# A change to a kernel

A Trainium2 kernel in raw Bass. Each change is traced through the code before it is run; then its result is given, and at the end why.

## The inputs

From the reference program:

~~~python
D_MODEL = 1024
BATCH = 1
SEQ = 256
DEPTH = 2
DEC_BATCH = 1
DEC_SEQ = 256
PAST_LEN = 128
HEAD_DIM = 64
N_Q_HEADS = 8
N_KV_HEADS = 2
Q_PER_KV = N_Q_HEADS // N_KV_HEADS
ATTN_WIDTH = N_Q_HEADS * HEAD_DIM
KV_WIDTH = N_KV_HEADS * HEAD_DIM
WINDOW = 128
ATTN_BLOCK = 128
KEY_SPAN = ATTN_BLOCK + 2 * WINDOW
ROPE_THETA = 10000.0
SSD_HEADS = 16
SSD_HEAD_DIM = 64
SSD_WIDTH = SSD_HEADS * SSD_HEAD_DIM
SSD_GROUPS = 2
SSD_HEADS_PER_GROUP = SSD_HEADS // SSD_GROUPS
SSD_STATE = 128
SSD_CONV = 5
SSD_CHUNK = 128
XBC_WIDTH = SSD_WIDTH + 2 * SSD_GROUPS * SSD_STATE
MIX_WIDTH = ATTN_WIDTH + SSD_WIDTH
IN_PROJ_WIDTH = ATTN_WIDTH + 2 * KV_WIDTH + SSD_WIDTH + XBC_WIDTH + 2 * SSD_HEADS
D_FF = 2816
FFN_CONV = 3
DEEPNORM_ALPHA = (2 * DEPTH) ** 0.25
DEEPNORM_BETA = (8 * DEPTH) ** -0.25
EPS = 1e-5
MASK_VALUE = -1e30
kernel_name = "hymba_style_bidir_ssd_swa_encoder"
_drawn_inputs = setup_inputs
def setup_inputs(seed: int = 0) -> dict:
    key = jax.random.key(seed)
    ks = jax.random.split(key, 24)
    f32 = jnp.float32
    nrm = lambda k, shape: jax.random.normal(k, shape, dtype=f32)
    dt0 = jnp.exp(jax.random.uniform(ks[9], (DEPTH, 2, SSD_HEADS), dtype=f32,
                                     minval=math.log(1e-3), maxval=math.log(1e-1)))
    return {
        "x_prompt": nrm(ks[0], (BATCH, SEQ, D_MODEL)),
        "x_sample": nrm(ks[1], (DEC_BATCH, DEC_SEQ, D_MODEL)),
        "ln_in_g": 1.0 + 0.02 * nrm(ks[2], (D_MODEL,)),
        "ln_in_b": 0.02 * nrm(ks[3], (D_MODEL,)),
        "w_in": nrm(ks[4], (DEPTH, D_MODEL, IN_PROJ_WIDTH)) * D_MODEL ** -0.5,
        "attn_sink": 0.5 * nrm(ks[5], (DEPTH, N_Q_HEADS)),
        "ssd_conv_w": nrm(ks[6], (DEPTH, SSD_CONV, XBC_WIDTH)) * SSD_CONV ** -0.5,
        "ssd_conv_b": 0.02 * nrm(ks[7], (DEPTH, XBC_WIDTH)),
        "ssd_a_log": jnp.log(jax.random.uniform(ks[8], (DEPTH, 2, SSD_HEADS), dtype=f32, minval=1.0, maxval=16.0)),
        "ssd_dt_bias": dt0 + jnp.log(-jnp.expm1(-dt0)),
        "ssd_d": 1.0 + 0.02 * nrm(ks[10], (DEPTH, SSD_HEADS)),
        "ssd_norm_g": 1.0 + 0.02 * nrm(ks[11], (DEPTH, SSD_WIDTH)),
        "w_out": nrm(ks[12], (DEPTH, MIX_WIDTH, D_MODEL)) * (MIX_WIDTH ** -0.5 * DEEPNORM_BETA),
        "ln1_g": 1.0 + 0.02 * nrm(ks[13], (DEPTH, D_MODEL)),
        "ln1_b": 0.02 * nrm(ks[14], (DEPTH, D_MODEL)),
        "w_up": nrm(ks[15], (DEPTH, D_MODEL, 2 * D_FF)) * D_MODEL ** -0.5,
        "ffn_conv_w": nrm(ks[16], (DEPTH, FFN_CONV, D_FF)) * FFN_CONV ** -0.5,
        "ffn_conv_b": 0.02 * nrm(ks[17], (DEPTH, D_FF)),
        "w_down": nrm(ks[18], (DEPTH, D_FF, D_MODEL)) * (D_FF ** -0.5 * DEEPNORM_BETA),
        "ln2_g": 1.0 + 0.02 * nrm(ks[19], (DEPTH, D_MODEL)),
        "ln2_b": 0.02 * nrm(ks[20], (DEPTH, D_MODEL)),
    }
def setup_inputs(seed=0):
    import zlib
    import numpy as np
    out = dict(_drawn_inputs(seed))
    spreads = {}
    factors = {'attn_sink': 8.0,
     'ssd_conv_b': 4.431,
     'ssd_d': 8.0,
     'ssd_norm_g': 6.741,
     'ffn_conv_b': 8.0}
    for name, (base, spread) in spreads.items():
        noise = np.random.default_rng([zlib.crc32(name.encode()), seed]).standard_normal(out[name].shape)
        drawn = base * np.exp(spread * noise) if base else spread * noise
        out[name] = __import__('jax').numpy.asarray(drawn.astype(out[name].dtype))
    for name, factor in factors.items():
        out[name] = (out[name] * factor).astype(out[name].dtype)
    return out
~~~

## The kernel

This version passes the check below. Parts that the changes do not touch are left out, as marked.

~~~python
from contextlib import ExitStack
import numpy as np
import concourse.bass as bass
from concourse import mybir
F32 = mybir.dt.float32
F32R = mybir.dt.float32r
ALU = mybir.AluOpType
ACT = mybir.ActivationFunctionType
AX_X = mybir.AxisListType.X
P = 128
DEPTH, D_MODEL, SEQ, NSEQ = 2, 1024, 256, 2
TOK = NSEQ * SEQ
BLK = 128
NBLK = TOK // BLK
HEAD = 64
QPK = 4
SSD_HEADS, SSD_WIDTH, STATE = 16, 1024, 128
HPG = 8
D_FF = 2816
CT = D_MODEL // P
FT = D_FF // P
ALPHA = (2 * DEPTH) ** 0.25
EPS = 1e-5
MASK = -1e30
SCALE = HEAD ** -0.5
U_DT = 0
U_K, U_V, U_Q = 1, 2, 3
U_CONV = 7
N_CONV = 12
U_Z = U_CONV + N_CONV
U_OUT = 27
N_OUT = 12
U_UP = U_OUT + N_OUT
U_DOWN = U_UP + 2 * FT
UNITS = U_DOWN + FT
RING = 5
AHEAD = RING - 1
LAST = 3
PM = {}
PF = {}
def _columns(table, widths):
    at = 0
    for name, w in widths:
        table[name] = (at, at + w)
        at += w
    return at
PM_W = _columns(PM, [("conv_w", N_CONV * 5), ("conv_b", N_CONV), ("norm_g", CT), ("sink", 8),
                     ("a_log", 32), ("dt_bias", 32), ("d_col", CT)])
PF_W = _columns(PF, [("conv_w", FT * 3), ("conv_b", FT), ("ln1_g", CT), ("ln1_b", CT),
                     ("ln2_g", CT), ("ln2_b", CT)])
CN = {}
CN_W = _columns(CN, [("ident", P), ("eps", 1), ("ln_g", CT), ("ln_b", CT), ("upper", P), ("lower", P), ("after", P),
                     ("before", P), ("cos", SEQ), ("sin", SEQ),
                     ("delta", HPG), ("neg_low", 1), ("is_a", 1), ("is_b", 1), ("a_of", 2), ("b_of", 2), ("cap", P)])
PAIRS = [(g, t) for g in range(2) for t in range(NBLK)]
PRODS = [(i, kind) for i in range(len(PAIRS)) for kind in ("fwd", "bwd", "off")]
CN_HEAD = CN["upper"][0]
ATTN = [(t, m) for t in range(NBLK) for m in range(2)]
A0 = 8
TOP = float(np.finfo(np.float32).max)
def mixer_schedule():
    steps = []
    for n in range(U_OUT):
# ... lines 64 to 69 left out
        if n == 1:
            steps += [("DTT", 0), ("SP", 0)]
        if n == 3:
            steps += [("AA", 0), ("AO", 0), ("SM", 0)]
        if n - 1 == U_V:
            steps += [("VT", 0)]
        if n == U_K:
# ... lines 77 to 79 left out
        a = n - 19
        if a >= 1:
            steps += [("SF", a), ("SE", 3 * a + 2)]
        steps += [("SH" if a >= 0 else "S", n + AHEAD)]
        if 0 <= i < 8:
            steps += [("AX", i)]
        steps += [("F", n)]
        if 0 <= i < 8:
            steps += [("AD", i), ("AN", i)]
        if n == 15:
# ... lines 90 to 102 left out
            steps += [("SILU", n - U_CONV)]
            if n - U_CONV >= 4:
                steps += [("XS", n - U_CONV)]
        if n == 17:
            steps += [("SB", 0), ("SE", 0), ("SC", 0)]
        elif n == 18:
            steps += [("SE", 1), ("SF", 0), ("SE", 2)]
        elif a >= 0:
# ... lines 111 to 114 left out
            steps += [("SW", a), ("SO", a)]
            if a < 7:
                steps += [("SC", a + 1), ("SE", 3 * a + 4)]
            steps += [("SL", n + AHEAD)]
            if a >= 1:
                steps += [("SY", a - 1)]
        if n == 23:
# ... lines 122 to 136 left out
SCHED = mixer_schedule()
FIRST_BANK = 2
PAIR_BANK = (2, 0, 4, 6)
TP_BANKS = ((2, 3, 0, 1), (4, 5, 6, 7))
NORMS = 2 * DEPTH + 1
def unit_bank(n):
    return FIRST_BANK + n if n < 2 else n % 2
def trunk(nc, x_in, units, pm_d, pf_d, cn_d, gb_d, h_d, y_d):
    ctx = ExitStack()
    with ctx:
        def sb(name, shape, dt=F32):
            return ctx.enter_context(nc.sbuf_tensor(name, shape, dt))
        def sem(name):
            return ctx.enter_context(nc.semaphore(name))
        STEP = 2048
# ... lines 152 to 157 left out
        KB = 1024
        ARENA_KB = 106
        arena_h = sb("arena_h", [P, CT * TOK])
        arena = sb("arena", [P, ARENA_KB * KB // 4])
        base_h = nc.sbuf_base - ARENA_KB * KB - CT * TOK * 4
# ... lines 163 to 165 left out
        st = sb("st", [P, NBLK, 4])
# ... lines 167 to 176 left out
        def at(name, kb, shape, dtype=F32, start=None):
            return nc.alloc_sbuf_tensor_at(name, shape, dtype, offset=(base if start is None else start) + int(kb * KB))
        hb = at("hb", 0, [P, NBLK, D_MODEL], start=base_h)
# ... lines 180 to 184 left out
        off_w = at("off_w", 16, [P, 2, NBLK, P], F32R)
# ... lines 186 to 199 left out
        heads = [at(f"heads{t}", kb, [P, HPG, P], F32R) for t, kb in enumerate((20, 24, 34, 38))]
        sp = at("sp", 90, [P, 8, 128])
# ... lines 202 to 210 left out
        hfm = at("hfm", 94, [P, CT, SEQ])
        gb = at("gb", 94, [P, 2, D_MODEL])
        junk = at("junk", 102, [P, D_MODEL])
        y1 = at("y1", 88, [P, D_MODEL])
        std = at("std", 92, [P, TOK])
        uhi = at("uhi", 0, [P, FT, TOK], F32R)
        ulo = at("ulo", 44, [P, FT, TOK], F32R)
# ... lines 218 to 220 left out
        ps = ctx.enter_context(nc.psum_tensor("ps", [P, 8, 512], F32))
        def f(view):
            return view.bitcast(F32)
        def cst(name, lo=0, hi=None):
            a, b = CN[name]
            return cn[:, a + lo:(b if hi is None else a + hi)]
        def pmc(name, lo=0, hi=None):
            a, b = PM[name]
            return pm[:, a + lo:(b if hi is None else a + hi)]
        ident = cst("ident")
        cn_head, cn_loaded, avg_set = sem("cn_head"), sem("cn_loaded"), sem("avg_set")
        x_loaded = [sem(f"x_loaded{t}") for t in range(NBLK)]
        pm_loaded, pf_loaded = sem("pm_loaded"), sem("pf_loaded")
        raw_loaded = [sem(f"raw_loaded{k}") for k in range(RING)]
        unit_hi, unit_split, unit_used = sem("unit_hi"), sem("unit_split"), sem("unit_used")
        y_stored = sem("y_stored")
        link = sem("dve_link")
        dt_copied, dt_abs, dt_exp = sem("dt_copied"), sem("dt_abs"), sem("dt_exp")
        dtx_done, la_done, dt_floor = sem("dtx_done"), sem("la_done"), sem("dt_floor")
        dt_log, ln_done = sem("dt_log"), sem("ln_done")
        own_high, off_high, own_split, off_split = sem("own_high"), sem("off_high"), sem("own_split"), sem("off_split")
        cum_done, own_done, off_done, heads_done = sem("cum_done"), sem("own_done"), sem("off_done"), sem("heads_done")
        ln_zeroed = sem("ln_zeroed")
# ... lines 244 to 257 left out
        acc_done, ln_sum, ln_mu, ln_var = sem("acc_done"), sem("ln_sum"), sem("ln_mu"), sem("ln_var")
        ln_std, ln_rstd, ln_normed = sem("ln_std"), sem("ln_rstd"), sem("ln_normed")
        ln_table, ln_half = sem("ln_table"), sem("ln_half")
        tp_full, fm_even, fm_odd, ln_hi = sem("tp_full"), sem("fm_even"), sem("fm_odd"), sem("ln_hi")
        h_spilled, h_loaded, gb_loaded, affined = sem("h_spilled"), sem("h_loaded"), sem("gb_loaded"), sem("affined")
        y_scaled, y_ready = sem("y_scaled"), sem("y_ready")
        h_low, h_lows = sem("h_low"), sem("h_lows")
        glu_center, glu_taps, glu_silu = sem("glu_center"), sem("glu_taps"), sem("glu_silu")
        glu_done, glu_hi, glu_ready = sem("glu_done"), sem("glu_hi"), sem("glu_ready")
        aux_use, y_use = {}, {}
        aux_free, y_free = [], []
        aux_counted, y_counted = {}, {}
        def take(use, free, counted, key, releases, counts=True):
            use[key] = len(free)
            free.append(releases)
            if counts:
                counted[key] = len(counted) + 1
        n_t = 0
        for what, i in SCHED:
# ... lines 277 to 300 left out
        AUX_N, Y_N = len(aux_counted), len(y_counted)
        def aux_bank(key):
            return 6 + aux_use[key] % 2
        def y_bank(key):
            return 4 + y_use[key] % 2
        def wait_aux_free(eng, L, key):
            n = aux_use[key] - 2
            if n >= 0:
                for s, per, count in aux_free[n]:
                    eng.wait_ge(s, L * per + count)
        def wait_y_free(eng, L, key):
            n = y_use[key] - 2
            if n >= 0:
                for s, per, count in y_free[n]:
                    eng.wait_ge(s, L * per + count)
        def wait_aux_full(eng, L, key):
            eng.wait_ge(aux_full, L * AUX_N + aux_counted[key])
        def wait_y_full(eng, L, key):
            eng.wait_ge(y_full, L * Y_N + y_counted[key])
        def unit(L, n):
            return L * UNITS + n
        def wait_high_low(eng, idx, s, j):
            if j == 0:
                eng.wait_ge(h_low, idx * NSEQ + s + 1)
            else:
                eng.wait_ge(h_lows, (idx * NSEQ + s) * 3 + j)
        def transposed(s, c):
            return ps[:, TP_BANKS[s][c // 2], (c % 2) * SEQ:(c % 2 + 1) * SEQ]
        def pair_of(x, s, j):
            return x[:, 2 * j:2 * j + 2, token_cols(s)]
        def token_cols(s):
            return slice(s * SEQ, (s + 1) * SEQ)
        def norm_columns(idx):
            if idx == 0:
                return cst("ln_g"), cst("ln_b")
            which = "ln1" if idx % 2 else "ln2"
            (g0, g1), (b0, b1) = PF[which + "_g"], PF[which + "_b"]
            return pf[:, g0:g1], pf[:, b0:b1]
        block = ctx.enter_context(nc.Block())
        @block.sync
        def _(sp_eng):
            def load(m):
                if m >= RING:
                    sp_eng.wait_ge(unit_used, m - RING + 1)
                sp_eng.dma_start(raw[:, m % RING, :], units[m]).then_inc(raw_loaded[m % RING], 16)
            def load_gb(idx):
                sp_eng.dma_start(gb[:], gb_d[idx].unsqueeze(0).broadcast_to((P, 2, D_MODEL))).then_inc(gb_loaded, 16)
            for t in range(2):
                sp_eng.dma_start(hb[:, t, :], x_in[t]).then_inc(x_loaded[t], 16)
            sp_eng.dma_start(cn[:, 0:CN_HEAD], cn_d[:, 0:CN_HEAD]).then_inc(cn_head, 16)
            load(0)
            load(1)
            for t in range(2, NBLK):
                sp_eng.dma_start(hb[:, t, :], x_in[t]).then_inc(x_loaded[t], 16)
            sp_eng.dma_start(cn[:, CN_HEAD:CN_W], cn_d[:, CN_HEAD:CN_W]).then_inc(cn_loaded, 16)
            for m in range(2, RING):
                load(m)
            for L in range(DEPTH):
                for n in range(UNITS):
                    if unit(L, n) >= RING:
                        load(unit(L, n))
                    if n == RING + 3:
                        sp_eng.wait_ge(ln_normed, L * 2 * NBLK + NBLK)
                        sp_eng.dma_start(h_d, hb[:]).then_inc(h_spilled, 16)
                    if n == U_OUT + RING + 2:
                        wait_aux_full(sp_eng, L, ("SD", 7))
                        load_gb(2 * L)
                        sp_eng.wait_ge(gated, L * 8 + 8)
                        sp_eng.wait_ge(seg_full, L * 16 + 16)
                        sp_eng.wait_ge(h_spilled, L * 16 + 16)
                        sp_eng.dma_start(ha[:], h_d).then_inc(h_loaded, 16)
                    if n == U_DOWN + RING + 1:
                        wait_high_low(sp_eng, 2 * L + 1, 1, 0)
                        wait_high_low(sp_eng, 2 * L + 1, 1, 3)
                        load_gb(2 * L + 1)
            sp_eng.wait_ge(affined, (NORMS - 1) * 2 * NBLK)
            load_gb(NORMS - 1)
            for t in range(NBLK):
                for half in range(2):
                    cols = slice(half * 512, (half + 1) * 512)
                    sp_eng.wait_ge(y_ready, 2 * t + half + 1)
                    sp_eng.dma_start(y_d[t][:, cols], hb[:, t, cols]).then_inc(y_stored, 16)
            sp_eng.wait_ge(y_stored, NBLK * 2 * 16)
        @block.gpsimd
        def _(pool):
            def lows(idx):
                for s in range(NSEQ):
                    for j in (1, 2, 3):
                        pool.wait_ge(ln_hi, (idx * NSEQ + s) * 4 + j + 1)
                        nc.gpsimd.tensor_tensor(pair_of(hlo, s, j), hfm[:, 2 * j:2 * j + 2, :], f(pair_of(hhi, s, j)),
                                                ALU.subtract).then_inc(h_lows, 1)
            def affine(idx, h):
                pool.wait_ge(gb_loaded, idx * 16 + 16)
                for t in range(NBLK):
                    nc.gpsimd.tensor_tensor(h[:, t, :], h[:, t, :], gb[:, 0, :], ALU.mult).then_inc(affined, 1)
                for t in range(NBLK):
                    pool.wait_ge(affined, idx * 2 * NBLK + t + 1)
                    nc.gpsimd.tensor_tensor(h[:, t, :], h[:, t, :], gb[:, 1, :], ALU.add).then_inc(affined, 1)
            nc.gpsimd.memset(avg[:], 1.0 / D_MODEL).then_inc(avg_set, 1)
            for L in range(DEPTH):
                if L:
                    wait_high_low(pool, 2 * L, 1, 0)
                    wait_high_low(pool, 2 * L, 1, 3)
                pool.dma_start(pm[:], pm_d[L]).then_inc(pm_loaded, 16)
                pool.dma_start(pf[:], pf_d[L]).then_inc(pf_loaded, 16)
                if L == 0:
                    lows(0)
                nc.gpsimd.memset(ln_dt[:, :, :, 1, :], 0.0).then_inc(ln_zeroed, 1)
                nc.gpsimd.memset(la_sides[:, 512:528], 0.0).then_inc(ln_zeroed, 1)
                pool.wait_ge(pm_loaded, L * 16 + 16)
                for what, i in SCHED:
                    if what == "AN":
                        pool.wait_ge(as_den, L * 8 + i + 1)
                        nc.gpsimd.tensor_tensor(sc[i % 2][:], sc[i % 2][:],
                                                ast[:, i % 2, 5, :].unsqueeze(2).broadcast_to((P, QPK, SEQ)),
                                                ALU.mult).then_inc(as_norm, 1)
                    elif what == "XS":
                        if i == 8:
                            pool.wait_ge(cb_done, L * 8 + 8)
                        pool.wait_ge(silu_done, L * N_CONV + i + 1)
                        c = i - 4
                        nc.gpsimd.tensor_tensor(x_d[c // 4][:, c % 4, :], xsc[:, i % 2, :],
                                                pmc("d_col", c, c + 1).broadcast_to((P, TOK)), ALU.mult).then_inc(xd_done, 1)
                    elif what == "MV":
                        if i == 0:
                            pool.wait_ge(cum_done, L + 1)
                            pool.wait_ge(as_full, L * 8 + 8)
                        elif i == 2:
                            wait_y_full(pool, L, ("AP", 6, 1))
                        elif i == 3:
                            wait_aux_full(pool, L, ("AV", 6))
                        nc.gpsimd.tensor_tensor(heads[i][:],
                                                cum_a[:, i * P:(i + 1) * P].unsqueeze(1).broadcast_to((P, HPG, P)),
                                                cst("delta").unsqueeze(2).broadcast_to((P, HPG, P)),
                                                ALU.mult).then_inc(heads_done, 1)
                pool.wait_ge(h_loaded, L * 16 + 16)
                affine(2 * L, ha)
                lows(2 * L + 1)
                pool.wait_ge(tp_full, (2 * L + 2) * NBLK)
                affine(2 * L + 1, hb)
                if L < DEPTH - 1:
                    lows(2 * L + 2)
        @block.scalar
        def _(act):
            A = nc.scalar.activation
            def split(m):
                if m < DEPTH * UNITS:
                    act.wait_ge(raw_loaded[m % RING], (m // RING) * 16 + 16)
                    A(whi[:, m % RING, :], raw[:, m % RING, :], ACT.Copy).then_inc(unit_hi, 1)
            def squares(idx, t):
                act.wait_ge(ln_mu, (idx - 1) * NBLK + t + 1)
                A(junk[:], hb[:, t, :], ACT.Square, bias=st[:, t, 1:2], accum_out=st[:, t, 2:3]).then_inc(ln_var, 1)
                act.wait_ge(ln_var, (idx - 1) * NBLK + t + 1)
                A(st[:, t, 3:4], st[:, t, 2:3], ACT.Sqrt, scale=1.0 / D_MODEL, bias=cst("eps")).then_inc(ln_std, 1)
            def root_first(t):
                act.wait_ge(ln_sum, t + 1)
                A(st[:, t, 3:4], st[:, t, 2:3], ACT.Sqrt, bias=cst("eps")).then_inc(ln_std, 1)
            def wide(idx, s, j):
                gam, bet = norm_columns(idx)
                act.wait_ge(tp_full, idx * NBLK + 2 * s + 2)
                if idx:
                    act.wait_ge(affined, idx * 2 * NBLK)
                if s:
                    wait_high_low(act, idx, 0, j)
                for c in (2 * j, 2 * j + 1):
                    A(hfm[:, c, :], transposed(s, c), ACT.Identity, scale=gam[:, c:c + 1],
                      bias=bet[:, c:c + 1]).then_inc(fm_odd, 1)
            def high(idx, s, j):
                if j % 2:
                    act.wait_ge(fm_odd, (idx * NSEQ + s) * 4 + j + 1)
                else:
                    act.wait_ge(fm_even, (idx * NSEQ + s) * 4 + j + 2)
                A(pair_of(hhi, s, j), hfm[:, 2 * j:2 * j + 2, :], ACT.Copy).then_inc(ln_hi, 1)
            def highs(idx, s):
                wide(idx, s, 1)
                high(idx, s, 0)
                high(idx, s, 1)
                wide(idx, s, 3)
                high(idx, s, 2)
                high(idx, s, 3)
            def layer_norm(idx, first):
                squares(idx, 0)
                squares(idx, 1)
                wide(idx, 0, 1)
                squares(idx, 2)
                high(idx, 0, 0)
                high(idx, 0, 1)
                high(idx, 0, 2)
                squares(idx, 3)
                wide(idx, 0, 3)
                high(idx, 0, 3)
                highs(idx, 1)
                split(first + 2)
                split(first + 3)
            def root_table():
                A(spare[:], cst("eps"), ACT.Sqrt).then_inc(ln_table, 1)
# ... lines 497 to 512 left out
            for L in range(DEPTH):
                act.wait_ge(pm_loaded, L * 16 + 16)
                for what, i in SCHED:
# ... lines 516 to 546 left out
                    elif what == "SILU":
# ... lines 548 to 553 left out
                        dst = bc[:, i, :] if i < 4 else xsc[:, i % 2, :]
                        A(dst, cv[:, i % 2, :], ACT.Tanh, scale=0.5).then_inc(conv_tanh, 1)
                    elif what == "SP":
                        act.wait_ge(dt_abs, L + 1)
                        A(sp[:, 2, :], sp[:, 1, :], ACT.Exp, scale=-1.0).then_inc(dt_exp, 1)
                        A(neg_a[:], pmc("a_log"), ACT.Exp).then_inc(dt_exp, 1)
                        act.wait_ge(dt_floor, L + 1)
                        A(sp[:, 2, :], sp[:, 4, :], ACT.Ln).then_inc(dt_log, 1)
                    elif what == "SM":
                        wait_aux_full(act, L, ("AA", 0))
                        A(own_hi[:], ps[:, aux_bank(("AA", 0)), :], ACT.Copy).then_inc(own_high, 1)
                        wait_aux_full(act, L, ("AO", 0))
                        for d in range(2):
# ... lines 567 to 645 left out
                if L < DEPTH - 1:
                    layer_norm(2 * L + 2, unit(L, UNITS))
                else:
                    for t in range(NBLK):
                        squares(2 * L + 2, t)
        @block.tensor
        def _(pe):
            mm = nc.tensor.matmul
            def three(out, slot, cols, xhi, xlo, start, stop):
                mm(out, whi[:, slot, cols], xhi, start=start, stop=False)
                mm(out, whi[:, slot, cols], xlo, start=False, stop=False)
                return mm(out, wlo[:, slot, cols], xhi, start=False, stop=stop)
            def by_columns(slot, bank):
                for c in range(CT):
                    last = three(ps[:, bank, :], slot, slice(c * P, (c + 1) * P), hhi[:, c, :], hlo[:, c, :],
                                 c == 0, c == CT - 1)
                last.then_inc(unit_used, 1)
            def keep_warm(n, bank):
                for _ in range(n):
                    mm(ps[:, bank, 0:P], avg[:], avg[:], start=True, stop=True)
            def first_units(idx, used):
                order = [(c, k) for k in range(2) for c in range(4)] + [(c, k) for c in range(4, CT) for k in range(2)]
                pe.wait_ge(unit_split, used + 1)
                for s in range(NSEQ):
                    for c, k in order:
# ... lines 671 to 676 left out
                                     hhi[:, c, token_cols(s)], hlo[:, c, token_cols(s)], c == 0, c == CT - 1)
                        if s and c == CT - 1:
                            last.then_inc(unit_used, 1)
                        if s == 0 and (c, k) == ((1, 1) if idx else (5, 1)):
                            transposes(idx, 2)
                        if s == 0 and (c, k) == ((3, 1) if idx else (7, 1)):
                            transposes(idx, 3)
                        if idx == 0 and s == 0 and (c, k) == (7, 1):
                            keep_warm(5, TP_BANKS[0][2])
            def transposes(idx, t):
                s = t // 2
                pe.wait_ge(ln_normed, idx * NBLK + t + 1)
                pe.wait_ge(ln_sum, idx * NBLK + 2 * s + 2)
                for c in range(CT):
                    last = nc.tensor.transpose(transposed(s, c)[:, (t % 2) * BLK:(t % 2 + 1) * BLK],
                                               hb[:, t, c * P:(c + 1) * P], ident)
                last.then_inc(tp_full, 1)
            def three_rows(bank, slot, xhi, xlo, start, stop):
                t, half = divmod(bank, 2)
                rows, cols = slice(t * BLK, (t + 1) * BLK), slice(half * 512, (half + 1) * 512)
                mm(ps[:, bank, :], xhi[:, rows], whi[:, slot, cols], start=start, stop=False)
                mm(ps[:, bank, :], xlo[:, rows], whi[:, slot, cols], start=False, stop=False)
                return mm(ps[:, bank, :], xhi[:, rows], wlo[:, slot, cols], start=False, stop=stop)
            def by_rows(slot, xhi, xlo, start=False, before=None, banks=range(8), ends=True):
                for b in banks:
                    if before and b in before:
                        pe.wait_ge(*before[b])
                    last = three_rows(b, slot, xhi, xlo, start, False)
                if ends:
                    last.then_inc(unit_used, 1)
# ... lines 707 to 719 left out
            def final_units(units3):
                for t in range(NBLK):
                    for half in range(2):
                        for j, (slot, xhi, xlo) in enumerate(units3):
                            last = three_rows(2 * t + half, slot, xhi, xlo, False, j == LAST - 1)
                        if half or t == NBLK - 1:
                            last.then_inc(acc_done, 1)
# ... lines 727 to 732 left out
            for L in range(DEPTH):
                for what, i in SCHED:
# ... lines 735 to 852 left out
                    elif what == "SF":
                        g, t = PAIRS[i]
                        if i == 0:
                            pe.wait_ge(off_done, L * 4 + 4)
                        pe.wait_ge(exp_done, L * 24 + 3 * i + 1)
                        d = 1 - t % 2
                        rows = slice(d * 64, d * 64 + 64)
                        for n in range(2):
                            last = mm(ps[:, 2 + 2 * (i % 2) + n, :], off_w[rows, g, t ^ 1, :],
                                      heads[t][rows, 4 * n:4 * n + 4, :].rearrange("p h q -> p (h q)"), start=True, stop=True)
                        last.then_inc(seg_full, 1)
                    elif what == "SD":
                        g, t = PAIRS[i]
# ... lines 866 to 951 left out
        def _(dve):
            V = nc.vector
            def split(m):
                if m < DEPTH * UNITS:
                    dve.wait_ge(unit_hi, m + 1)
                    V.tensor_tensor(wlo[:, m % RING, :], raw[:, m % RING, :], f(whi[:, m % RING, :]),
                                    ALU.subtract).then_inc(unit_split, 1)
            def sums(idx, t, last_unit=0):
                if t < NBLK - 1:
                    dve.wait_ge(acc_done, (idx - 1) * (NBLK - 1) + t + 1)
                else:
                    dve.wait_ge(unit_used, last_unit)
                dve.wait_ge(affined, (idx - 1) * 2 * NBLK + NBLK + t + 1)
                h = ha if idx % 2 else hb
                V.scalar_tensor_tensor(out=hb[:, t, :].rearrange("p (b n) -> p b n", b=2),
                                       in0=h[:, t, :].rearrange("p (b n) -> p b n", b=2), scalar=ALPHA,
                                       in1=ps[:, 2 * t:2 * t + 2, :], op0=ALU.mult, op1=ALU.add,
                                       accum_out=st[:, t, 0:1]).then_inc(ln_sum, 1)
                dve.wait_ge(ln_sum, idx * NBLK + t + 1)
                V.tensor_scalar(st[:, t, 1:2], st[:, t, 0:1], -1.0 / D_MODEL, None, ALU.mult).then_inc(ln_mu, 1)
            def moments(t):
                dve.wait_ge(x_loaded[t], 16)
                for half in range(2):
                    V.bn_stats(moms[:, t, half, :], hb[:, t, half * 512:(half + 1) * 512]).then_inc(ln_half, 1)
                dve.wait_ge(ln_half, 2 * t + 2)
                V.bn_aggr(st[:, t, 1:3], moms[:, t, :, :]).then_inc(ln_sum, 1)
            def normed_first(t):
                rstd(0, t)
                dve.wait_ge(ln_rstd, t + 1)
                V.tensor_scalar(hb[:, t, :], hb[:, t, :], st[:, t, 1:2], st[:, t, 3:4], ALU.subtract, ALU.mult).then_inc(ln_normed, 1)
            def rstd(idx, t):
                dve.wait_ge(ln_std, idx * NBLK + t + 1)
                V.reciprocal(st[:, t, 3:4], st[:, t, 3:4]).then_inc(ln_rstd, 1)
            def normed(idx, t):
                rstd(idx, t)
                dve.wait_ge(ln_rstd, idx * NBLK + t + 1)
                V.tensor_scalar(hb[:, t, :], hb[:, t, :], st[:, t, 1:2], st[:, t, 3:4], ALU.add, ALU.mult).then_inc(ln_normed, 1)
            def affine(idx, s, j):
                gam, bet = norm_columns(idx)
                dve.wait_ge(tp_full, idx * NBLK + 2 * s + 2)
                if idx:
                    dve.wait_ge(affined, idx * 2 * NBLK)
                if s:
                    wait_high_low(dve, idx, 0, j)
                for c in (2 * j, 2 * j + 1):
                    V.tensor_scalar(hfm[:, c, :], transposed(s, c), gam[:, c:c + 1], bet[:, c:c + 1],
                                    ALU.mult, ALU.add).then_inc(fm_even, 1)
            def low(idx, s, j):
                dve.wait_ge(ln_hi, (idx * NSEQ + s) * 4 + j + 1)
                V.tensor_tensor(pair_of(hlo, s, j), hfm[:, 2 * j:2 * j + 2, :], f(pair_of(hhi, s, j)),
                                ALU.subtract).then_inc(h_low, 1)
            def layer_norm(idx, first):
                for t in range(2):
                    sums(idx, t)
                    normed(idx, t)
                sums(idx, 2)
                affine(idx, 0, 0)
                affine(idx, 0, 2)
                low(idx, 0, 0)
                sums(idx, 3, first)
                normed(idx, 2)
                normed(idx, 3)
                affine(idx, 1, 0)
                affine(idx, 1, 2)
                low(idx, 1, 0)
                split(first + 2)
                split(first + 3)
            moments(0)
            moments(1)
# ... lines 1021 to 1024 left out
            affine(0, 0, 0)
            affine(0, 0, 2)
            low(0, 0, 0)
            split(1)
            moments(2)
            moments(3)
            normed_first(2)
            normed_first(3)
            affine(0, 1, 0)
            affine(0, 1, 2)
            low(0, 1, 0)
            split(2)
            split(3)
            count = [0]
            def chain(ins):
                count[0] += 1
                ins.then_inc(link, 1)
                dve.wait_ge(link, count[0])
            for L in range(DEPTH):
                dve.wait_ge(pm_loaded, L * 16 + 16)
                for what, i in SCHED:
# ... lines 1046 to 1075 left out
                    elif what == "SP":
# ... lines 1077 to 1102 left out
                            V.tensor_scalar(sides[:, :, side, :].rearrange("p (n r) h -> p n r h", r=2),
                                            U2.rearrange("p (n h) -> p n h", h=16).unsqueeze(2).broadcast_to((P, 8, 2, 16)),
                                            1.0 - 2 * side, None, ALU.mult).then_inc(la_done, 1)
                        dve.wait_ge(dt_log, L + 1)
                        V.tensor_tensor(ln_dt[:, :, :, 0, :],
                                        E_.rearrange("p (n h) -> p n h", h=16).unsqueeze(2).broadcast_to((P, 8, 2, 16)),
                                        X.rearrange("p (n h) -> p n h", h=16).unsqueeze(2).broadcast_to((P, 8, 2, 16)),
                                        ALU.min).then_inc(ln_done, 1)
                    elif what == "SM":
                        dve.wait_ge(own_high, L + 1)
# ... lines 1113 to 1123 left out
                        for j in range(2):
                            V.tensor_scalar(own_w[:, j, :, :].rearrange("p t s -> p (t s)"), f(own_z[:]), cst("b_of", j, j + 1),
                                            cst("a_of", j, j + 1), ALU.mult, ALU.add).then_inc(own_done, 1)
                        dve.wait_ge(off_split, L * 2 + 2)
                        for d in range(2):
                            rows = slice(d * 64, d * 64 + 64)
                            for g in range(2):
                                dst = off_w[rows, g, :, :].rearrange("p (a b) s -> p a b s", b=2)[:, :, d, :]
# ... lines 1132 to 1259 left out
                for t in range(NBLK):
# ... lines 1261 to 1271 left out
                        V.tensor_scalar(st[:, t, 1:2], st[:, t, 0:1], st[:, t, 2:3], -1.0 / D_MODEL, ALU.add,
                                        ALU.mult).then_inc(ln_mu, 1)
                    dve.wait_ge(ln_mu, (idx - 1) * NBLK + t + 1)
                    V.scalar_tensor_tensor(out=y1[:], in0=hb[:, t, :], scalar=st[:, t, 1:2], in1=gb[:, 0, :],
                                           op0=ALU.add, op1=ALU.mult).then_inc(y_scaled, 1)
                    rstd(idx, t)
                    dve.wait_ge(ln_rstd, idx * NBLK + t + 1)
                    dve.wait_ge(y_scaled, t + 1)
                    for half in range(2):
                        cols = slice(half * 512, (half + 1) * 512)
                        V.scalar_tensor_tensor(out=hb[:, t, cols], in0=y1[:, cols], scalar=st[:, t, 3:4], in1=gb[:, 1, cols],
                                               op0=ALU.mult, op1=ALU.add).then_inc(y_ready, 1)
def constants():
    k = np.arange(P)[:, None]
    q = np.arange(P)[None, :]
    freq = np.float32(10000.0) ** (-np.arange(0, HEAD, 2, dtype=np.float32) / np.float32(HEAD))
    ang = np.arange(SEQ, dtype=np.float32)[None, :] * freq[np.arange(P) % (HEAD // 2)][:, None]
    row = np.arange(P)
    sign = np.where(row % HEAD < HEAD // 2, np.float32(-1), np.float32(1))[:, None]
    is_a = (row // 16) % 2 == 1
    own = ((row // HPG) % 2)[:, None] == np.arange(2)[None, :]
    return {
        "delta": (row % HPG)[:, None] == np.arange(HPG)[None, :], "neg_low": np.where(row % 64 >= 32, -1.0, 0.0)[:, None],
        "is_a": is_a[:, None], "is_b": ~is_a[:, None], "a_of": own & is_a[:, None], "b_of": own & ~is_a[:, None],
        "cap": np.where(q <= k, np.float32(TOP), np.float32(MASK)), "ident": np.eye(P), "upper": q >= k, "lower": q <= k,
        "after": k > q, "before": k < q, "cos": np.cos(ang), "sin": sign * np.sin(ang),
        "eps": np.full((P, 1), EPS),
    }
# ... lines 1300 to 1302 left out
    def by_columns(w):
        n = w.shape[1] // P
        return w.reshape(CT, P, n, P).transpose(2, 1, 0, 3).reshape(n, P, D_MODEL)
    def channels(v):
        return v.reshape(-1, P).T
    def everywhere(v):
        return np.broadcast_to(v.reshape(1, -1), (P, v.size))
    x = np.concatenate([x_prompt.reshape(SEQ, D_MODEL), x_sample.reshape(SEQ, D_MODEL)])
    gb = np.stack([np.stack([ln_in_g, ln_in_b])] + [np.stack(v) for i in range(DEPTH)
                   for v in ((ln1_g[i], ln1_b[i]), (ln2_g[i], ln2_b[i]))])
# ... lines 1313 to 1347 left out
def kernel(**inputs):
# ... lines 1349 to 1352 left out
    for name, a in lay_out(**{k: np.asarray(v) for k, v in inputs.items()}).items():
        a = np.ascontiguousarray(a)
        arrays[f"in_{name}"] = a
        args.append(nc.dram_tensor(f"in_{name}", a.shape, mybir.dt.from_np(a.dtype), kind="ExternalInput").ap())
    h_d = nc.dram_tensor("h_kept", (P, NBLK, D_MODEL), F32, kind="Internal").ap()
    y_d = nc.dram_tensor("out_y", (NBLK, P, D_MODEL), F32, kind="ExternalOutput").ap()
# ... lines 1359 to 1363 left out
~~~

## The check

Each version is built for the chip and then run in the instruction-level simulator with its race detector on. The run must end, and the outputs must be finite and agree with the reference within bounds. A version can fail by a data race, a semaphore race, a deadlock, NaN or inf, wrong values, a read of memory that it has not written, or a refusal by the build. The simulator fills memory that was never written with NaN and refuses most reads of bytes that still belong to an earlier tile.

## Change 1, to the kernel above

~~~diff
--- before.py
+++ after.py
@@ -70,6 +70,8 @@
         if n == 1:
             steps += [("DTT", 0), ("SP", 0)]
         if n == 3:
+            steps += [("SP2", 0)]
+        if n == 5:
             steps += [("AA", 0), ("AO", 0), ("SM", 0)]
         if n - 1 == U_V:
             steps += [("VT", 0)]
@@ -80,9 +82,9 @@
         a = n - 19
         if a >= 1:
             steps += [("SF", a), ("SE", 3 * a + 2)]
-        steps += [("SH" if a >= 0 else "S", n + AHEAD)]
         if 0 <= i < 8:
             steps += [("AX", i)]
+        steps += [("SH" if n >= U_CONV else "S", n + AHEAD)]
         steps += [("F", n)]
         if 0 <= i < 8:
             steps += [("AD", i), ("AN", i)]
@@ -103,6 +105,7 @@
             steps += [("SILU", n - U_CONV)]
             if n - U_CONV >= 4:
                 steps += [("XS", n - U_CONV)]
+            steps += [("SL", n + AHEAD)]
         if n == 17:
             steps += [("SB", 0), ("SE", 0), ("SC", 0)]
         elif n == 18:
@@ -115,7 +118,8 @@
             steps += [("SW", a), ("SO", a)]
             if a < 7:
                 steps += [("SC", a + 1), ("SE", 3 * a + 4)]
-            steps += [("SL", n + AHEAD)]
+            if n >= U_Z:
+                steps += [("SL", n + AHEAD)]
             if a >= 1:
                 steps += [("SY", a - 1)]
         if n == 23:
@@ -211,7 +215,7 @@
         hfm = at("hfm", 94, [P, CT, SEQ])
         gb = at("gb", 94, [P, 2, D_MODEL])
         junk = at("junk", 102, [P, D_MODEL])
-        y1 = at("y1", 88, [P, D_MODEL])
+        y1 = [at("y1_0", 88, [P, D_MODEL]), at("y1_1", -CT * TOK * 4 // KB, [P, D_MODEL], start=base_h)]
         std = at("std", 92, [P, TOK])
         uhi = at("uhi", 0, [P, FT, TOK], F32R)
         ulo = at("ulo", 44, [P, FT, TOK], F32R)
@@ -230,6 +234,7 @@
         ident = cst("ident")
         cn_head, cn_loaded, avg_set = sem("cn_head"), sem("cn_loaded"), sem("avg_set")
         x_loaded = [sem(f"x_loaded{t}") for t in range(NBLK)]
+        x_left = [sem(f"x_left{t}") for t in range(2)]
         pm_loaded, pf_loaded = sem("pm_loaded"), sem("pf_loaded")
         raw_loaded = [sem(f"raw_loaded{k}") for k in range(RING)]
         unit_hi, unit_split, unit_used = sem("unit_hi"), sem("unit_split"), sem("unit_used")
@@ -237,7 +242,7 @@
         link = sem("dve_link")
         dt_copied, dt_abs, dt_exp = sem("dt_copied"), sem("dt_abs"), sem("dt_exp")
         dtx_done, la_done, dt_floor = sem("dtx_done"), sem("la_done"), sem("dt_floor")
-        dt_log, ln_done = sem("dt_log"), sem("ln_done")
+        dt_log, ln_done, off_zeroed = sem("dt_log"), sem("ln_done"), sem("off_zeroed")
         own_high, off_high, own_split, off_split = sem("own_high"), sem("off_high"), sem("own_split"), sem("off_split")
         cum_done, own_done, off_done, heads_done = sem("cum_done"), sem("own_done"), sem("off_done"), sem("heads_done")
         ln_zeroed = sem("ln_zeroed")
@@ -262,6 +267,7 @@
         h_spilled, h_loaded, gb_loaded, affined = sem("h_spilled"), sem("h_loaded"), sem("gb_loaded"), sem("affined")
         y_scaled, y_ready = sem("y_scaled"), sem("y_ready")
         h_low, h_lows = sem("h_low"), sem("h_lows")
+        y_normed, y_shifted = sem("y_normed"), sem("y_shifted")
         glu_center, glu_taps, glu_silu = sem("glu_center"), sem("glu_taps"), sem("glu_silu")
         glu_done, glu_hi, glu_ready = sem("glu_done"), sem("glu_hi"), sem("glu_ready")
         aux_use, y_use = {}, {}
@@ -320,10 +326,10 @@
         def unit(L, n):
             return L * UNITS + n
         def wait_high_low(eng, idx, s, j):
-            if j == 0:
-                eng.wait_ge(h_low, idx * NSEQ + s + 1)
+            if j < 2:
+                eng.wait_ge(h_low, (idx * NSEQ + s) * 2 + j + 1)
             else:
-                eng.wait_ge(h_lows, (idx * NSEQ + s) * 3 + j)
+                eng.wait_ge(h_lows, (idx * NSEQ + s) * 2 + j - 1)
         def transposed(s, c):
             return ps[:, TP_BANKS[s][c // 2], (c % 2) * SEQ:(c % 2 + 1) * SEQ]
         def pair_of(x, s, j):
@@ -346,7 +352,9 @@
             def load_gb(idx):
                 sp_eng.dma_start(gb[:], gb_d[idx].unsqueeze(0).broadcast_to((P, 2, D_MODEL))).then_inc(gb_loaded, 16)
             for t in range(2):
-                sp_eng.dma_start(hb[:, t, :], x_in[t]).then_inc(x_loaded[t], 16)
+                for half in range(2):
+                    cols = slice(half * 512, (half + 1) * 512)
+                    sp_eng.dma_start(hb[:, t, cols], x_in[t][:, cols]).then_inc((x_left if half == 0 else x_loaded)[t], 16)
             sp_eng.dma_start(cn[:, 0:CN_HEAD], cn_d[:, 0:CN_HEAD]).then_inc(cn_head, 16)
             load(0)
             load(1)
@@ -357,35 +365,38 @@
                 load(m)
             for L in range(DEPTH):
                 for n in range(UNITS):
-                    if unit(L, n) >= RING:
-                        load(unit(L, n))
-                    if n == RING + 3:
-                        sp_eng.wait_ge(ln_normed, L * 2 * NBLK + NBLK)
-                        sp_eng.dma_start(h_d, hb[:]).then_inc(h_spilled, 16)
-                    if n == U_OUT + RING + 2:
+                    if n == U_OUT + RING:
                         wait_aux_full(sp_eng, L, ("SD", 7))
                         load_gb(2 * L)
                         sp_eng.wait_ge(gated, L * 8 + 8)
                         sp_eng.wait_ge(seg_full, L * 16 + 16)
                         sp_eng.wait_ge(h_spilled, L * 16 + 16)
                         sp_eng.dma_start(ha[:], h_d).then_inc(h_loaded, 16)
+                    if unit(L, n) >= RING:
+                        load(unit(L, n))
+                    if n == RING + 3:
+                        sp_eng.wait_ge(ln_normed, L * 2 * NBLK + NBLK)
+                        sp_eng.dma_start(h_d, hb[:]).then_inc(h_spilled, 16)
                     if n == U_DOWN + RING + 1:
-                        wait_high_low(sp_eng, 2 * L + 1, 1, 0)
+                        wait_high_low(sp_eng, 2 * L + 1, 1, 1)
                         wait_high_low(sp_eng, 2 * L + 1, 1, 3)
                         load_gb(2 * L + 1)
             sp_eng.wait_ge(affined, (NORMS - 1) * 2 * NBLK)
             load_gb(NORMS - 1)
-            for t in range(NBLK):
+            for t in range(2):
+                sp_eng.wait_ge(y_shifted, t + 1)
+                sp_eng.dma_start(y_d[t], hb[:, t, :]).then_inc(y_stored, 16)
+            for t in range(2, NBLK):
                 for half in range(2):
                     cols = slice(half * 512, (half + 1) * 512)
-                    sp_eng.wait_ge(y_ready, 2 * t + half + 1)
+                    sp_eng.wait_ge(y_ready, 2 * (t - 2) + half + 1)
                     sp_eng.dma_start(y_d[t][:, cols], hb[:, t, cols]).then_inc(y_stored, 16)
-            sp_eng.wait_ge(y_stored, NBLK * 2 * 16)
+            sp_eng.wait_ge(y_stored, 6 * 16)
         @block.gpsimd
         def _(pool):
             def lows(idx):
                 for s in range(NSEQ):
-                    for j in (1, 2, 3):
+                    for j in (2, 3):
                         pool.wait_ge(ln_hi, (idx * NSEQ + s) * 4 + j + 1)
                         nc.gpsimd.tensor_tensor(pair_of(hlo, s, j), hfm[:, 2 * j:2 * j + 2, :], f(pair_of(hhi, s, j)),
                                                 ALU.subtract).then_inc(h_lows, 1)
@@ -399,7 +410,7 @@
             nc.gpsimd.memset(avg[:], 1.0 / D_MODEL).then_inc(avg_set, 1)
             for L in range(DEPTH):
                 if L:
-                    wait_high_low(pool, 2 * L, 1, 0)
+                    wait_high_low(pool, 2 * L, 1, 1)
                     wait_high_low(pool, 2 * L, 1, 3)
                 pool.dma_start(pm[:], pm_d[L]).then_inc(pm_loaded, 16)
                 pool.dma_start(pf[:], pf_d[L]).then_inc(pf_loaded, 16)
@@ -407,6 +418,7 @@
                     lows(0)
                 nc.gpsimd.memset(ln_dt[:, :, :, 1, :], 0.0).then_inc(ln_zeroed, 1)
                 nc.gpsimd.memset(la_sides[:, 512:528], 0.0).then_inc(ln_zeroed, 1)
+                nc.gpsimd.memset(f(off_w[:]), 0.0).then_inc(off_zeroed, 1)
                 pool.wait_ge(pm_loaded, L * 16 + 16)
                 for what, i in SCHED:
                     if what == "AN":
@@ -440,6 +452,10 @@
                 affine(2 * L + 1, hb)
                 if L < DEPTH - 1:
                     lows(2 * L + 2)
+            pool.wait_ge(gb_loaded, (NORMS - 1) * 16 + 16)
+            for t in range(2):
+                pool.wait_ge(y_normed, t + 1)
+                nc.gpsimd.tensor_tensor(hb[:, t, :], hb[:, t, :], gb[:, 1, :], ALU.add).then_inc(y_shifted, 1)
         @block.scalar
         def _(act):
             A = nc.scalar.activation
@@ -557,6 +573,7 @@
                         act.wait_ge(dt_abs, L + 1)
                         A(sp[:, 2, :], sp[:, 1, :], ACT.Exp, scale=-1.0).then_inc(dt_exp, 1)
                         A(neg_a[:], pmc("a_log"), ACT.Exp).then_inc(dt_exp, 1)
+                    elif what == "SP2":
                         act.wait_ge(dt_floor, L + 1)
                         A(sp[:, 2, :], sp[:, 4, :], ACT.Ln).then_inc(dt_log, 1)
                     elif what == "SM":
@@ -646,8 +663,13 @@
                 if L < DEPTH - 1:
                     layer_norm(2 * L + 2, unit(L, UNITS))
                 else:
+                    idx = 2 * L + 2
                     for t in range(NBLK):
-                        squares(2 * L + 2, t)
+                        squares(idx, t)
+                        if t < 2:
+                            act.wait_ge(ln_rstd, idx * NBLK + t + 1)
+                            act.wait_ge(y_scaled, t + 1)
+                            A(hb[:, t, :], y1[t][:], ACT.Copy, scale=st[:, t, 3:4]).then_inc(y_normed, 1)
         @block.tensor
         def _(pe):
             mm = nc.tensor.matmul
@@ -677,12 +699,10 @@
                                      hhi[:, c, token_cols(s)], hlo[:, c, token_cols(s)], c == 0, c == CT - 1)
                         if s and c == CT - 1:
                             last.then_inc(unit_used, 1)
-                        if s == 0 and (c, k) == ((1, 1) if idx else (5, 1)):
+                        if s == 0 and (c, k) == ((1, 1) if idx else (4, 1)):
                             transposes(idx, 2)
-                        if s == 0 and (c, k) == ((3, 1) if idx else (7, 1)):
+                        if s == 0 and (c, k) == ((3, 1) if idx else (5, 1)):
                             transposes(idx, 3)
-                        if idx == 0 and s == 0 and (c, k) == (7, 1):
-                            keep_warm(5, TP_BANKS[0][2])
             def transposes(idx, t):
                 s = t // 2
                 pe.wait_ge(ln_normed, idx * NBLK + t + 1)
@@ -855,11 +875,9 @@
                         if i == 0:
                             pe.wait_ge(off_done, L * 4 + 4)
                         pe.wait_ge(exp_done, L * 24 + 3 * i + 1)
-                        d = 1 - t % 2
-                        rows = slice(d * 64, d * 64 + 64)
                         for n in range(2):
-                            last = mm(ps[:, 2 + 2 * (i % 2) + n, :], off_w[rows, g, t ^ 1, :],
-                                      heads[t][rows, 4 * n:4 * n + 4, :].rearrange("p h q -> p (h q)"), start=True, stop=True)
+                            last = mm(ps[:, 2 + 2 * (i % 2) + n, :], off_w[:, g, t ^ 1, :],
+                                      heads[t][:, 4 * n:4 * n + 4, :].rearrange("p h q -> p (h q)"), start=True, stop=True)
                         last.then_inc(seg_full, 1)
                     elif what == "SD":
                         g, t = PAIRS[i]
@@ -970,8 +988,8 @@
                 dve.wait_ge(ln_sum, idx * NBLK + t + 1)
                 V.tensor_scalar(st[:, t, 1:2], st[:, t, 0:1], -1.0 / D_MODEL, None, ALU.mult).then_inc(ln_mu, 1)
             def moments(t):
-                dve.wait_ge(x_loaded[t], 16)
                 for half in range(2):
+                    dve.wait_ge((x_left if half == 0 and t < 2 else x_loaded)[t], 16)
                     V.bn_stats(moms[:, t, half, :], hb[:, t, half * 512:(half + 1) * 512]).then_inc(ln_half, 1)
                 dve.wait_ge(ln_half, 2 * t + 2)
                 V.bn_aggr(st[:, t, 1:3], moms[:, t, :, :]).then_inc(ln_sum, 1)
@@ -1008,12 +1026,14 @@
                 affine(idx, 0, 0)
                 affine(idx, 0, 2)
                 low(idx, 0, 0)
+                low(idx, 0, 1)
                 sums(idx, 3, first)
                 normed(idx, 2)
                 normed(idx, 3)
                 affine(idx, 1, 0)
                 affine(idx, 1, 2)
                 low(idx, 1, 0)
+                low(idx, 1, 1)
                 split(first + 2)
                 split(first + 3)
             moments(0)
@@ -1025,6 +1045,7 @@
             affine(0, 0, 0)
             affine(0, 0, 2)
             low(0, 0, 0)
+            low(0, 0, 1)
             split(1)
             moments(2)
             moments(3)
@@ -1033,6 +1054,7 @@
             affine(0, 1, 0)
             affine(0, 1, 2)
             low(0, 1, 0)
+            low(0, 1, 1)
             split(2)
             split(3)
             count = [0]
@@ -1103,6 +1125,8 @@
                             V.tensor_scalar(sides[:, :, side, :].rearrange("p (n r) h -> p n r h", r=2),
                                             U2.rearrange("p (n h) -> p n h", h=16).unsqueeze(2).broadcast_to((P, 8, 2, 16)),
                                             1.0 - 2 * side, None, ALU.mult).then_inc(la_done, 1)
+                    elif what == "SP2":
+                        X, E_ = sp[:, 0, :], sp[:, 2, :]
                         dve.wait_ge(dt_log, L + 1)
                         V.tensor_tensor(ln_dt[:, :, :, 0, :],
                                         E_.rearrange("p (n h) -> p n h", h=16).unsqueeze(2).broadcast_to((P, 8, 2, 16)),
@@ -1125,6 +1149,7 @@
                             V.tensor_scalar(own_w[:, j, :, :].rearrange("p t s -> p (t s)"), f(own_z[:]), cst("b_of", j, j + 1),
                                             cst("a_of", j, j + 1), ALU.mult, ALU.add).then_inc(own_done, 1)
                         dve.wait_ge(off_split, L * 2 + 2)
+                        dve.wait_ge(off_zeroed, L + 1)
                         for d in range(2):
                             rows = slice(d * 64, d * 64 + 64)
                             for g in range(2):
@@ -1272,14 +1297,16 @@
                         V.tensor_scalar(st[:, t, 1:2], st[:, t, 0:1], st[:, t, 2:3], -1.0 / D_MODEL, ALU.add,
                                         ALU.mult).then_inc(ln_mu, 1)
                     dve.wait_ge(ln_mu, (idx - 1) * NBLK + t + 1)
-                    V.scalar_tensor_tensor(out=y1[:], in0=hb[:, t, :], scalar=st[:, t, 1:2], in1=gb[:, 0, :],
+                    V.scalar_tensor_tensor(out=y1[t % 2][:], in0=hb[:, t, :], scalar=st[:, t, 1:2], in1=gb[:, 0, :],
                                            op0=ALU.add, op1=ALU.mult).then_inc(y_scaled, 1)
                     rstd(idx, t)
+                    if t < 2:
+                        continue
                     dve.wait_ge(ln_rstd, idx * NBLK + t + 1)
                     dve.wait_ge(y_scaled, t + 1)
                     for half in range(2):
                         cols = slice(half * 512, (half + 1) * 512)
-                        V.scalar_tensor_tensor(out=hb[:, t, cols], in0=y1[:, cols], scalar=st[:, t, 3:4], in1=gb[:, 1, cols],
+                        V.scalar_tensor_tensor(out=hb[:, t, cols], in0=y1[t % 2][:, cols], scalar=st[:, t, 3:4], in1=gb[:, 1, cols],
                                                op0=ALU.mult, op1=ALU.add).then_inc(y_ready, 1)
 def constants():
     k = np.arange(P)[:, None]
~~~

### Trace

1. The hunks, in order.
 - Schedule: `("SP2", 0)` at n=3; AA/AO/SM move from n=3 to n=5; `AX` goes before the split; `SH` from n>=7; `SL` joins the SILU block, and is conditional on `n >= U_Z` in the later one.
 - `y1` becomes two tiles, the second at base_h minus 16 KiB.
 - New semaphores: `x_left`, `off_zeroed`, `y_normed`, `y_shifted`.
 - `wait_high_low` is renumbered for two DVE lows and two Pool lows per sequence.
 - SP: halved x loads for t<2; the gb/ha block at n=32 before `load`; new output stores, total 6*16.
 - Pool: `lows` over (2, 3), a memset of `off_w`, a final add. ACT: SP2, and a Copy with scale in the last norm.
 - PE: transposes at (4,1) and (5,1), `keep_warm` removed, SF over 128 rows.
 - DVE: half waits in `moments`, `low(...,1)`, SP2, an `off_zeroed` wait, and a final loop that stops early for t<2.

2. Does every unit still get exactly one low split? `SH` is now used for n=7..18 and n=19..26, for units 11..30. `SL` at n>=19 serves 23..30. Units 11..22 need `SL` in the block that holds `("SILU", n - U_CONV)`, where 12 conv units give n=7..18. The block's condition is left out (mixer_schedule), but the index forces that range. `SL(n+4)` precedes `F(n+4)`, `unit_hi` comes from the earlier `SH`, and SP reloads a slot only after `unit_used`. Counts rise by one in unit order.

3. Does SP2 read intact values? ACT writes `sp[:, 2, :]` by Ln after `dt_floor >= L+1`. DVE waits `dt_log >= L+1`, then takes min of `sp[:, 2, :]` and `sp[:, 0, :]`. The formula min(log dt, x) fits row 0 as x. `sp` lies at 90 to 94 KiB; no printed mixer write lands there between n=1 and n=3. The original X and E_ bindings are left out. AA/AO bank indices come from walking SCHED, so moving VT ahead of AA is counted automatically.

4. Low counts. s=0, idx=0: DVE raises `h_low` to 1 and 2; s=1 to 3 and 4. `wait_high_low` asks (0*2+1)*2+1+1=4 for j=1. Pool raises `h_lows` to 1, 2, then 3, 4; j=3, s=1 asks 2+2=4. At idx=4, s=1, j=1 the demand would be 20, consistent. The gb load at U_DOWN+6 waits both last lows, covering all four lows that read `hfm` (94 to 102 KiB).

5. Can `low(idx, 0, 1)` before `sums(idx, 3)` block? It waits `ln_hi` for j=1. ACT reaches `high(idx, 0, 1)` after squares(0..2) and `wide(idx, 0, 1)`; squares(2) needs `ln_mu` from `sums(idx, 2)`, already issued. Squares(3) comes later. No cycle. Second half: `wide(idx, 1, 1)` waits h_low of s=0, j=1, which precedes `sums(idx, 3)`. At idx 0 ACT's order is left out. `low(0,0,0)` already needed `high(0,0,0)` before `moments(2)`, and `highs` issues high 0 and high 1 adjacently; that leaves only a small doubt.

6. x loads: each half has its own semaphore at 16, `moments` waits the matching one before each `bn_stats`, and for t=2, 3 `x_left` is never indexed. `normed_first` follows both waits on DVE.

7. PE first_units: transposes(0,2) needs `ln_normed` 3 and `ln_sum` 4. DVE's path to those (low, split(1), moments, normed_first) waits on ACT and the DMAs, and on no PE work beyond tp_full 2. The transposes target banks 4..7, first_units banks 2 and 3. The removed `keep_warm` wrote bank 0 and carried no increment. The pair waits inside first_units are left out.

8. SF over 128 rows. For t=0: d=1, block t^1=1. DVE writes `off_w` rows 64..127 at b=1, so rows 0..63 of that block must be zero. For t=3: block 2, rows 0..63 written, the rest zero. Pool zeroes all 4 KiB first, and DVE waits `off_zeroed >= L+1` before its writes; PE waits `off_done` 4. `heads[t]` is written on all 128 partitions, from `cum_a`, which MV already reads in full, so 0 times a finite value adds nothing. The memset is through the F32 view, a Pool write to SBUF; zero has the same bits either way.

9. Does that memset hit live bytes at 16 to 20 KiB? `uhi` covers 0 to 44 KiB. For L=1, Pool has waited lows of idx 2, which follow transposes on PE and hence all down-projection matmuls (MATMULs complete in program order, as the Trainium skill's TensorE page states). SF of L=0 is older still. `heads` begins at 20. Other tiles of the hidden layout lines may lie there early in the mixer; this is not settled by the print.

10. SP order: at n=32 SP waits SD 7, gated 8 and seg_full 16 with loads 0..31 issued. In the loop, splits reach unit 26+4=30, so SD 7 and the last gate are satisfiable unless the left-out tail puts split(32) before SY 7. Loads 32..34 no longer precede these waits, so unit_used is only known to be 27 instead of 30. The gb region's mixer readers are guarded by SD 7, ha's by gated and seg_full; whether out units 27..29 read ha's bytes depends on a left-out offset.

11. Second `y1`: (-8*512*4)//1024 = -16, so 4 KiB starting 16 KiB below `arena_h`. That is the size of an [P, CT, TOK] tile such as hhi or hlo, whose declaration is left out. Those two are last read by the L=1 up-projection; final writes follow `acc_done` of the down-projection, so such a tile would be dead. No space grows.

12. Reuse of y1[0]: DVE's t=2 write must follow ACT's Copy at t=0. DVE at t=1 runs `rstd`, waiting `ln_std` 18. That is ACT's Sqrt for t=1, issued after Copy(0) and itself held behind a DVE round trip. The skill calls ACT strict FIFO, and the increment fires on completion. Likewise y1[1] at t=3 follows Copy(1) by `ln_std` 19. The `continue` comes after `rstd`, so ln_rstd still reaches 18, and later 20.

13. Final tiles: ACT's Copy waits ln_rstd and y_scaled, so DVE has finished reading hb[t]. ACT computes with fp32 scale `st[:, t, 3:4]`, a [P,1] operand, the form Identity already uses; the skill lists pointer scale generally. Pool waits `y_normed` t+1 and gb_loaded 80, adds gb row 1, then SP waits `y_shifted`. SP loaded gb(4) after affined 32, which is 4 calls of 8. Remaining tiles: y_ready 1..4 map to t=2, 3. Stores: 2+4=6, total 96. The arithmetic (h+mean term)*g*rstd+b is unchanged.

14. No printed fault remains. The riskiest new access is DVE's reuse of `y1[0]` at t=2, closed by `V.reciprocal`'s preceding `dve.wait_ge(ln_std, idx * NBLK + t + 1)` at t=1. Residual risks, ranked: the early gb/ha DMA at n=32, the memset over hidden neighbours of `off_w`, and the tile beneath `arena_h`. The forecast is a pass.

Verdict before the run: it passes the check (chance of passing: 77 in 100).

### Result

The version passed the check. It also gave the right result on a Trainium2 chip.

## Why change 1 passed

A near version failed with a data race:

~~~text
RaceCondition: Single-core race (core 0)
WRITE(y1_1_98) without proper synchronization with prior op READ(ulo_101) which is PE instruction #6184, but this WRITE is only synchronized with PE instructions through #6170.
Prior Instruction I-9352 :  PE Matmult out=[dt.float32@ps_set+2560:[[4096, 128], [1, 512]]] in=[dt.float32r@whi_set+3584:[[5120, 128], [1, 512]], dt.float32r@ulo_101_set+10496:[[11264, 128], [1, 128]]] start_tensor_calc=False stop_tensor_calc=False tile_size=(128, 128) tile_position=(0, 0) 
[cut]
~~~

From that version to this one:

~~~diff
--- before.py
+++ after.py
@@ -216,5 +216,5 @@
         gb = at("gb", 94, [P, 2, D_MODEL])
         junk = at("junk", 102, [P, D_MODEL])
-        y1 = [at("y1_0", 88, [P, D_MODEL]), at("y1_1", 84, [P, D_MODEL])]
+        y1 = [at("y1_0", 88, [P, D_MODEL]), at("y1_1", -CT * TOK * 4 // KB, [P, D_MODEL], start=base_h)]
         std = at("std", 92, [P, TOK])
         uhi = at("uhi", 0, [P, FT, TOK], F32R)
~~~

The fragile place is the second `y1` tile. `ulo` is [P, 22, 512] in 4 bytes: 44 KiB from 44, so it ends at 88. `at("y1_0", 88, ...)` starts just above it. The near version's `at("y1_1", 84, ...)` covered 84 to 88, which is units 20 and 21.

Its message fits: the `ulo` offset 10496 is 20*512+256, unit 20, token block 2. Output offset 2560 is bank 5, and `three_rows` gives t=2, half=1. `final_units` goes through t in order, and for each t it reads the last three units (`LAST = 3`, so 19 to 21) at that block's rows. DVE's `y1_1` write is likely the t=1 one. It was ordered only through PE #6170, while PE #6184 still read `ulo` for block 2.

The passing line `at("y1_1", -CT * TOK * 4 // KB, ..., start=base_h)` puts those 4 KiB 16 KiB below `arena_h`, outside the arena and so clear of `ulo`. The tile that lived there is declared in left-out lines. It is likely `hhi` or `hlo`, whose last readers are up-projection matmuls, issued before the down-projection. The Trainium skill's TensorE page says MATMULs complete in program order, so a completed down-projection increment covers them.

The rule, from the code and the message: the bytes of a tile reused during the last norm must be dead for all token blocks, not only the finished one.

The trace in hindsight. Step 11 decided it: -16 KiB recounts, and it argues that an `hhi`- or `hlo`-sized tile is dead by then. It guessed the tile, because the declaration is left out, and did not compare with `ulo`'s end at 88. Step 14 ranked the t=2 reuse of `y1[0]` above this placement, though the placement is where the near version broke. The pass settles for the simulator the doubts of steps 5, 9 and 10 and the hidden tile of step 11; the correct result on the chip agrees. Steps 2, 3, 5, 7, 9, 10 and 11 rested partly on left-out lines.

To carry over. When a scratch tile is added at a fixed offset for a final stage, compute the byte range of each tile it overlays and find its last reader over all token blocks, since a wait for one finished block does not free operands that later blocks still read.
